# A change to a kernel

A Trainium2 kernel in raw Bass. Each change is traced through the code before it is run; then its result is given, and at the end why.

## The inputs

From the reference program:

~~~python
D_MODEL = 1024
BATCH = 1
SEQ = 1024
DEPTH = 1
DEC_BATCH = 8
DEC_SEQ = 1
PAST_LEN = 2048
PAGE_SIZE = 128
FFN_DIM = 2816
RWKV_HEADS = 8
RWKV_HEAD = 64
RWKV_DIM = RWKV_HEADS * RWKV_HEAD
DECAY_LORA = 64
ICLR_LORA = 64
GATE_LORA = 128
RWKV_PROJ = 3 * RWKV_DIM + DECAY_LORA + ICLR_LORA + GATE_LORA
LNX_EPS = 64e-5
MLA_HEADS = 8
QK_NOPE = 64
QK_ROPE = 32
V_HEAD = 64
Q_LORA = 768
KV_LORA = 256
CACHE_W = KV_LORA + QK_ROPE
MLA_SCALE = (QK_NOPE + QK_ROPE) ** -0.5
ROPE_BASE = 10000.0
Q_BLOCK = 128
MEM_TOKENS = 256
MEM_HEADS = 4
MEM_HEAD_DIM = 128
MEM_DIM = MEM_HEADS * MEM_HEAD_DIM
N_BRANCH = 3
IN_PROJ = RWKV_PROJ + Q_LORA + KV_LORA + QK_ROPE + MEM_DIM + N_BRANCH * D_MODEL
IN_SPLITS = (RWKV_PROJ,
             RWKV_PROJ + Q_LORA,
             RWKV_PROJ + Q_LORA + KV_LORA,
             RWKV_PROJ + Q_LORA + KV_LORA + QK_ROPE,
             RWKV_PROJ + Q_LORA + KV_LORA + QK_ROPE + MEM_DIM)
RMS_EPS = 1e-6
PAGE_POOL_SPARE = 4
~~~

The reference program's inputs, by name, type and shape:

~~~text
x_prompt: float32 [1, 1024, 1024]
x_sample: float32 [8, 1, 1024]
cache_mla: float32 [1, 160, 128, 288]
state_rwkv: float32 [1, 8, 8, 64, 64]
state_shift: float32 [1, 8, 1792]
cache_mem_k: float32 [1, 8, 256, 4, 128]
cache_mem_v: float32 [1, 8, 256, 4, 128]
page_table: int32 [8, 16]
mem_prompt: float32 [1, 256, 1024]
ffn1_pre: float32 [1, 1024]
ffn1_post: float32 [1, 1024]
ffn1_gate: float32 [1, 1024, 2816]
ffn1_up: float32 [1, 1024, 2816]
ffn1_down: float32 [1, 2816, 1024]
mix_pre: float32 [1, 1024]
mix_post: float32 [1, 1024]
w_in: float32 [1, 1024, 6432]
rwkv_mu: float32 [1, 1792]
rwkv_w0: float32 [1, 512]
rwkv_w2: float32 [1, 64, 512]
rwkv_a0: float32 [1, 512]
rwkv_a2: float32 [1, 64, 512]
rwkv_g2: float32 [1, 128, 512]
rwkv_k_k: float32 [1, 512]
rwkv_k_a: float32 [1, 512]
rwkv_r_k: float32 [1, 8, 64]
rwkv_lnx_g: float32 [1, 512]
rwkv_lnx_b: float32 [1, 512]
rwkv_w_o: float32 [1, 512, 1024]
mla_q_norm: float32 [1, 768]
mla_w_qb: float32 [1, 768, 768]
mla_kv_norm: float32 [1, 256]
mla_w_uk: float32 [1, 256, 8, 64]
mla_w_uv: float32 [1, 256, 8, 64]
mla_w_o: float32 [1, 512, 1024]
mem_norm: float32 [1, 1024]
mem_w_k: float32 [1, 1024, 512]
mem_w_v: float32 [1, 1024, 512]
mem_w_o: float32 [1, 512, 1024]
w_out: float32 [1, 1024, 1024]
ffn2_pre: float32 [1, 1024]
ffn2_post: float32 [1, 1024]
ffn2_gate: float32 [1, 1024, 2816]
ffn2_up: float32 [1, 1024, 2816]
ffn2_down: float32 [1, 2816, 1024]
~~~

## The kernel

This version passes the check below. Parts that the changes do not touch are left out, as marked.

~~~python
import numpy as np
import concourse.bass as bass
from concourse import mybir
from contextlib import ExitStack
F32 = mybir.dt.float32
ALU = mybir.AluOpType
ACT = mybir.ActivationFunctionType
AX = mybir.AxisListType
P = 128
D = 1024
DT = D // P
SEQ = 1024
DEC = 8
T = SEQ + DEC
NT = 3
TG = T // NT
FFN = 2816
FT = FFN // P
RMS_EPS = 1e-6
class Count:
    def __init__(self, k, name):
        self.sem = k.nc.alloc_semaphore(name=name)
        k.semaphores.append(self.sem)
        self.n = 0
    def up(self, instruction, by=1):
        instruction.then_inc(self.sem, by)
        self.n += by
        return self.n
# ... lines 29 to 32 left out
        before, k.semaphores = k.semaphores, []
# ... lines 34 to 54 left out
def load_x(k):
# ... lines 56 to 61 left out
    bank = [k.ps[s][:, :].rearrange("p (f t) -> p f t", f=4) for s in range(4)]
# ... lines 63 to 113 left out
def store_y(k, src):
# ... lines 115 to 120 left out
    bank = [k.ps[s][:, :].rearrange("p (f t) -> p f t", f=4) for s in range(4)]
# ... lines 122 to 182 left out
    def __init__(self, k, name, src, n, cols, half=1.0):
        self.k, self.src, self.n, self.cols, self.half = k, src, n, cols, half
# ... lines 185 to 190 left out
        self.act_s = Steps(k, name + "_squares", [("sq", f) for f in range(n)] + ["root"])
        self.dve_s = Steps(k, name + "_pairs", [("pair", i) for i in range(n // 2)] + ["sum", "inverse"])
        self.pe_s = Steps(k, name + "_sums", list(range(n // 2)) + ["spread"])
        self.chain = Count(k, name + "_inverse_chain")
    def columns(self, op):
        ins = op(self.k.rms_col[:, 0:self.full], self.sums[:, 0:self.full, :])
# ... lines 197 to 217 left out
        ins = self.columns(lambda out, x: self.k.nc.vector.reciprocal(out, out))
# ... lines 219 to 238 left out
def rms_norm(k, name, src, n, gain, dst=None, residual=None, half=1.0, cols=T, to_src=False, fetch=None):
# ... lines 240 to 246 left out
    with nc.Block() as block:
# ... lines 248 to 257 left out
        def add(eng, f):
            return eng.tensor_tensor(to[:, f, :], out[:, f, :], residual[:, f, :], ALU.add)
# ... lines 260 to 281 left out
def project(k, name, x, kt, w_dram, col0, n, out):
# ... lines 283 to 287 left out
    src = w_dram.rearrange("(f p) n -> p f n", p=P)
    def load(sp, s, i):
        sp.dma_start(w[:, s], src[:, :, bass.ds(col0 + i * P, P)]).then_inc(landed[s].sem, 16)
    with nc.Block() as block:
# ... lines 292 to 313 left out
        def _(act):
            act.sem_inc(stored.sem, 2 * NT)
# ... lines 316 to 323 left out
class Steps:
    def __init__(self, k, name, steps, primed=False):
        self.sem = k.nc.alloc_semaphore(name=name)
        k.semaphores.append(self.sem)
        self.steps, self.per, self.primed, self.at = list(steps), len(steps), primed, 0
    def prime(self, eng):
        eng.sem_inc(self.sem, self.per)
    def done(self, ins, step):
        assert self.steps[self.at % self.per] == step, (self.steps[self.at % self.per], step)
        self.at += 1
        ins.then_inc(self.sem, 1)
    def wait(self, eng, step, it=0, before=0):
        n = self.steps.index(step) + 1 + self.per * (int(self.primed) - before)
        eng.wait_ge(self.sem, it * self.per + n)
RH, RN = 8, 64
RD = RH * RN
RT = RD // P
RPROJ = 3 * RD + 64 + 64 + 128
RPT = RPROJ // P
CH = 64
# ... lines 344 to 355 left out
def rwkv_vectors(k):
# ... lines 357 to 364 left out
    pe_s = Steps(k, "vec_products", [(m, j) for j in J for m in "za"] + [("sum", j) for j in J])
    act_s = Steps(k, "vec_functions", ["tanh", "gate"] + [(m, j) for j in J for m in "sa"] +
                  [("root", j) for j in J] + [(m, j) for j in J for m in ("up", "down", "prev")])
    dve_s = Steps(k, "vec_elementwise", [(m, j) for j in J for m in ("sq",)] +
                  [("kn", j) for j in J] + [(m, j) for j in J for m in ("cum", "scaled")])
    chain = Count(k, "vec_chain")
# ... lines 371 to 375 left out
    with nc.Block() as block:
# ... lines 377 to 382 left out
        def _(pe):
# ... lines 384 to 398 left out
            act_s.wait(pe, ("a", RT - 1))
            for j in J:
                dve_s.wait(pe, ("sq", j))
# ... lines 402 to 433 left out
        def _(dve):
            def link(ins):
                chain.up(ins)
                dve.wait_ge(chain.sem, chain.n)
# ... lines 438 to 440 left out
                dve_s.done(nc.vector.tensor_tensor(k.A[:, 4 + j], kn[:, j], kn[:, j], ALU.mult), ("sq", j))
# ... lines 442 to 451 left out
            dve_s.wait(dve, ("kn", RT - 1))
# ... lines 453 to 464 left out
                link(nc.vector.tensor_tensor(a_[:, j, 0:SEQ], a_[:, j, 0:SEQ], down, ALU.mult))
                act_s.wait(dve, ("prev", j))
                dve_s.done(nc.vector.scalar_tensor_tensor(out=kn[:, j, 0:SEQ], in0=kn[:, j, 0:SEQ], scalar=-1.0,
                                                          in1=prev, op0=ALU.mult, op1=ALU.mult), ("scaled", j))
# ... lines 469 to 592 stand in the diff
                    if s == 1:
                        dve_s.wait(pe, ("state", 0), it)
# ... lines 595 to 683 stand in the diff
    names = "rwkvab"
    srcs = [k.C[:, 8:12], k.C[:, 0:4], k.C[:, 12:16], k.C[:, 16:20], k.A[:, 0:4], k.C[:, 4:8]]
    W = k.W[:, :, :].rearrange("p s c -> p (s c)")
    S = W[:, 0:2048].rearrange("p (i j) -> p i j", j=RN)
    tmp = W[:, 2048:4096].rearrange("p (i j) -> p i j", j=RN)
    rows = k.rwflat[0:DEC, 0:6 * RD].rearrange("p (m c) -> p m c", m=6)
# ... lines 690 to 695 left out
    turned = Count(k, "vectors_turned")
# ... lines 697 to 700 left out
    chain = Count(k, "step_chain")
# ... lines 702 to 709 left out
    state = k.io["state_rwkv"][0].rearrange("b h (x i) j -> (b h x) i j", x=2)
    state_out = k.io["wkv_sample"][0].rearrange("b h (x i) j -> (b h x) i j", x=2)
    with nc.Block() as block:
        @block.sync
        def _(sp):
            sp.dma_start(S, state).then_inc(state_landed.sem, 16)
            sp.wait_ge(copied.sem, 6)
            sp.dma_start(rows2, rows).then_inc(put.sem, 16)
# ... lines 718 to 727 left out
            sp.dma_start(state_out, S).then_inc(stored.sem, 16)
# ... lines 729 to 734 left out
        def _(pe):
            for m in range(6):
# ... lines 737 to 740 left out
                ins.then_inc(turned.sem, 1)
# ... lines 742 to 753 left out
        def _(act):
            nc.scalar.activation(srcs[1][:, :, SEQ:T], srcs[1][:, :, SEQ:T], ACT.Exp, scale=-DECAY)\
                .then_inc(decayed.sem, 1)
            for m in range(6):
                act.wait_ge(turned.sem, m + 1)
                nc.scalar.activation(rows[:, m], k.ps[m][0:DEC, :], ACT.Copy).then_inc(copied.sem, 1)
# ... lines 760 to 766 left out
        def _(dve):
            def link(ins):
                chain.up(ins)
                dve.wait_ge(chain.sem, chain.n)
# ... lines 771 to 782 left out
            nc.vector.tensor_tensor(S, S, tmp, ALU.add).then_inc(stepped.sem, 1)
            dve.wait_ge(stepped.sem, 1)
            link(nc.vector.tensor_tensor(tmp, S, over_rows(0), ALU.mult))
            nc.vector.tensor_reduce(o, tmp, AX.X, ALU.add).then_inc(stepped.sem, 1)
@stage
def rwkv_finish(k):
# ... lines 789 to 792 left out
    pe_s = Steps(k, "fin_sums", [(m, j) for j in J for m in ("mean", "bonus", "var", "g")])
    act_s = Steps(k, "fin_functions", [(m, j) for j in J for m in ("root", "g")])
    dve_s = Steps(k, "fin_elementwise", [(m, j) for j in J for m in ("rk", "centred", "done")])
    chain = Count(k, "fin_chain")
# ... lines 797 to 800 left out
    with nc.Block() as block:
# ... lines 802 to 842 left out
        def _(dve):
            def link(ins):
                chain.up(ins)
                dve.wait_ge(chain.sem, chain.n)
            for j in J:
# ... lines 848 to 850 left out
                for g in G:
                    nc.vector.scalar_tensor_tensor(out=o[:, j, grp(g)], in0=k.ps[g][:, 0:TG], scalar=-1.0 / RN,
                                                   in1=o[:, j, grp(g)], op0=ALU.mult, op1=ALU.add)\
                        .then_inc(chain.sem, 1)
                chain.n += NT
                dve.wait_ge(chain.sem, chain.n)
                dve_s.done(nc.vector.tensor_tensor(square, o[:, j], o[:, j], ALU.mult), ("centred", j))
                pe_s.wait(dve, ("bonus", j))
                for g in G:
                    nc.vector.tensor_tensor(out[:, j, grp(g)], k.ps[3 + g][:, 0:TG], v[:, j, grp(g)], ALU.mult)\
                        .then_inc(chain.sem, 1)
# ... lines 862 to 870 left out
                dve_s.done(nc.vector.tensor_tensor(out[:, j], out[:, j], k.gbuf[:, :], ALU.mult), ("done", j))
# ... lines 872 to 913 left out
def ffn_core(k, name, w_gate, w_up, w_down):
# ... lines 915 to 917 left out
    U = ("gu0", "gu1", "down")
# ... lines 919 to 925 left out
    pe_s = Steps(k, name + "_products", gu_steps + dn_steps, primed=True)
# ... lines 927 to 929 left out
    act_s = Steps(k, name + "_functions", steps_of(("sig", "hi")), primed=True)
    dve_s = Steps(k, name + "_sums", steps_of(("silu", "h", "lo")) + dn_steps, primed=True)
    first = Count(k, name + "_first_weights_high")
# ... lines 933 to 937 left out
    def load(sp, u, i):
# ... lines 939 to 1076 left out
class SplitWeights:
    def __init__(self, k, name, src, n):
        self.k, self.src, self.n = k, src, n
# ... lines 1080 to 1084 left out
    def load(self, sp, s, i):
# ... lines 1086 to 1111 left out
        ins = k.nc.tensor.matmul(out, parts[:, a, cols], k.XR[:, b, f, grp(g)],
                                 start=first and n == 0, stop=last and n == 2)
# ... lines 1114 to 1117 left out
    src = w_dram.rearrange("(f p) n -> p f n", p=P)
# ... lines 1119 to 1171 left out
def rwkv_project(k):
    nc = k.nc
    n = RPT
    src = k.io["w_in"][0].rearrange("(f p) n -> p f n", p=P)
# ... lines 1176 to 1182 left out
    chain = Count(k, "rwkv_mix_chain")
# ... lines 1184 to 1187 left out
    rows = k.C[0:DEC + 1, 16:18, :].rearrange("p a t -> p (a t)")[:, 0:RPROJ]
    rows_out = k.A[0:DEC + 1, 0:2, :].rearrange("p a t -> p (a t)")[:, 0:RPROJ]
    before = k.sq[:, 1, 0:RPT * DEC].rearrange("p (j b) -> p j b", b=DEC)
# ... lines 1191 to 1193 left out
    with nc.Block() as block:
# ... lines 1195 to 1229 left out
        def _(act):
# ... lines 1231 to 1246 left out
            for q in range(4):
                act.wait_ge(rows_ready.sem, q + 1)
                wide = min(4 * P, RPROJ - 4 * q * P)
# ... lines 1250 to 1300 left out
NOPE, ROPE, VH = 64, 32, 64
# ... lines 1302 to 1309 left out
MTOK = MEM // P
# ... lines 1311 to 1327 left out
    pe_s = Steps(k, "pe_products", ["key", "swap"] + [("rows", i) for i in range(NQ + 1)])
    act_s = Steps(k, "pe_copies", ["w", "key"] + [("rows", i) for i in range(NQ + 1)])
    dve_s = Steps(k, "pe_rotated", ["w", "cos", "sin", "key"])
# ... lines 1331 to 1404 left out
def prompt_attention(k, name, mla):
# ... lines 1406 to 1413 left out
    wide = VH if mla else P
# ... lines 1415 to 1426 left out
    blocks = [n // P for n in keys]
# ... lines 1428 to 1434 left out
    pe_s = Steps(k, name + "_products", [(s, x) for s in S2 for x in head_steps + (["swap"] if mla else []) + order],
                 primed=True)
    act_s = Steps(k, name + "_functions",
                  [(s, x) for s in S2 for x in head_steps + [y for y in order for y in
                   ([("exp", y[1])] if y[0] == "S" else [("T", y[1])] if y[0] == "T" else [("O", y[1])])]],
                  primed=True)
    dve_s = Steps(k, name + "_softmax",
                  [(s, x) for s in S2 for x in ["q"] + [(m, i) for i in range(nq) for m in ("max", "prob")]],
                  primed=True)
    pool_s = Steps(k, name + "_operands", [(x, s) for s in S2 for x in ("high", "low", "kv")]) if not mla else None
    chain = Count(k, name + "_chain")
    links = [0]
    per_chain = 2 * ((1 if mla else 0) + 2 * nq)
    with nc.Block() as block:
# ... lines 1449 to 1485 left out
        def _(pe):
            def settled():
                pe.sem_inc(k.settled.sem, 1)
            pe_s.prime(pe)
            with pe.Fori(0, heads // 2) as it:
                for s in S2:
# ... lines 1492 to 1528 left out
                    for m, i in order:
                        if m == "S":
# ... lines 1531 to 1536 left out
                            for b in range((keys[i] + 511) // 512):
                                n = min(512, keys[i] - 512 * b)
                                last = mla and b == (keys[i] - 1) // 512
# ... lines 1540 to 1553 left out
                        else:
# ... lines 1555 to 1557 left out
                            lo = VH * s if mla else 0
# ... lines 1559 to 1565 left out
        def _(act):
            act_s.prime(act)
            with act.Fori(0, heads // 2) as it:
                for s in S2:
# ... lines 1570 to 1581 left out
                    for m, i in order:
# ... lines 1583 to 1591 left out
                        else:
                            pe_s.wait(act, (s, ("O", i)), it)
                            lo = VH * s if mla else 0
                            at = bass.ds(it, 1) if mla else bass.ds(it * 2 + s, 1)
# ... lines 1596 to 1636 left out
def decode_attention(k):
# ... lines 1638 to 1645 left out
    turned = [k.ps[0:3], k.ps[3:6]]
# ... lines 1647 to 1653 left out
    rs = misc[:, 432:440]
# ... lines 1655 to 1675 left out
    pe_s = Steps(k, "dec_products", order, primed=True)
    act_s = Steps(k, "dec_copies", act_order, primed=True)
    dve_s = Steps(k, "dec_softmax", dve_order, primed=True)
    chain = Count(k, "dec_chain")
# ... lines 1680 to 1689 left out
    def pages(eng, it, s, part):
# ... lines 1691 to 1693 left out
        with eng.Fori(0, NPAGE // 4) as pair:
            at = []
# ... lines 1696 to 1702 left out
    with nc.Block() as block:
# ... lines 1704 to 1719 left out
        def _(pe):
            def settled():
                pe.sem_inc(k.settled.sem, 1)
# ... lines 1723 to 1800 left out
            for h in range(MH_):
                lo = (h % 2) * VH
# ... lines 1803 to 1814 left out
        def _(act):
            for j in range(4):
                set_pe.wait(act, ("wukT", j))
                dst = k.W[0:NOPE, 0, 512 * j:512 * (j + 1)]
# ... lines 1819 to 1889 left out
def memory_keys(k, gain):
# ... lines 1891 to 1895 left out
    rows = [k.C[:, 10, 0:MTOK * 512].rearrange("p (t c) -> p t c", t=MTOK), k.memV]
# ... lines 1897 to 1899 left out
    pe_s = Steps(k, "mem_turned", range(4))
    act_s = Steps(k, "mem_copied", range(4))
# ... lines 1902 to 1930 left out
    pe_s = Steps(k, "mem_multiplied", [(m, t) for m in range(2) for t in range(MTOK)] + ["kT0", "kT1"])
    act_s = Steps(k, "mem_rows", [(m, t) for m in range(2) for t in range(MTOK)] + ["kT0", "kT1"])
# ... lines 1933 to 1967 left out
def decode_memory(k):
# ... lines 1969 to 1977 left out
    rs = k.W[:, 1, 132:164]
    pe_s = Steps(k, "dm_products", ["q", "mT", "mB", "sum"] + [("o", b) for b in B8])
    act_s = Steps(k, "dm_copies", ["q", "exp"])
    dve_s = Steps(k, "dm_softmax", [("s", b) for b in B8] + ["mx", "diag", "sub", "rs", "out"])
# ... lines 1982 to 1984 left out
    chain = Count(k, "dm_chain")
    def rows(src, b):
        return src[0, b].rearrange("(t p) h c -> p t (h c)", p=P)
    with nc.Block() as block:
# ... lines 1989 to 2030 left out
        def _(dve):
            def link(ins):
                chain.up(ins)
                dve.wait_ge(chain.sem, chain.n)
# ... lines 2035 to 2057 left out
            dve_s.wait(dve, "rs")
# ... lines 2059 to 2063 left out
def merge(k):
# ... lines 2065 to 2075 left out
    pe_s = Steps(k, "merge_products", steps, primed=True)
    act_s = Steps(k, "merge_functions", work, primed=True)
    dve_s = Steps(k, "merge_sums", [x for m in work for x in ([m] if m[0] == "w" or m[0] == 0 else [("mult",) + m, m])],
                  primed=True)
    first = Count(k, "merge_first_weights_high")
# ... lines 2081 to 2092 left out
    with nc.Block() as block:
        @block.sync
        def _(sp):
# ... lines 2096 to 2100 left out
            def refill(j, last):
                for b in B3:
                    if b:
                        dve_s.wait(sp, ("w", b), j)
                        sp.sem_inc(k.settled.sem, 1)
                        load_gate(sp, b, j + 1)
                    pe_s.wait(sp, (b, NT - 1), j)
                    sp.sem_inc(k.settled.sem, 1)
                    load_out(sp, b, j + 1)
                if not last:
                    dve_s.wait(sp, ("w", 0), j)
                    sp.sem_inc(k.settled.sem, 1)
# ... lines 2113 to 2117 left out
        def _(pe):
            pe_s.prime(pe)
            pe.wait_ge(first_split.sem, 1)
            with pe.Fori(0, DT) as j:
                for b in B3:
                    dve_s.wait(pe, ("w", b), j, before=1 if b == 0 else 0)
                    pe.wait_ge(out_landed[b].sem, j * 16 + 16)
                    for g in G:
                        if b:
                            dve_s.wait(pe, (b - 1, g) if b == 1 else ("mult", b - 1, g), j)
                        else:
                            dve_s.wait(pe, ("mult", NB - 1, g), j, before=1)
# ... lines 2130 to 2137 left out
        def _(act):
            act.wait_ge(gate_landed[0].sem, 16)
            nc.scalar.activation(parts[0][:, 0, :], raw[0], ACT.Copy).then_inc(first.sem, 1)
            act_s.prime(act)
            def once(j, last):
                for m in work:
                    if m[0] == "w":
                        b = m[1]
                        if b:
                            act.wait_ge(gate_landed[b].sem, j * 16 + 16)
                            pe_s.wait(act, (b, NT - 1), j, before=1)
# ... lines 2149 to 2159 left out
                    else:
                        dve_s.wait(act, (NB - 1, g), j, before=1)
# ... lines 2162 to 2164 left out
        def _(dve):
            dve.wait_ge(first.sem, 1)
# ... lines 2167 to 2169 left out
            def once(j, last):
                for m in work:
# ... lines 2172 to 2185 left out
                    dve_s.done(nc.vector.tensor_tensor(t, t, x, ALU.mult), ("mult",) + m)
                    dve_s.wait(dve, ("mult",) + m, j)
                    dve_s.wait(dve, (b - 1, g), j)
                    dve_s.done(nc.vector.tensor_tensor(out, out, t, ALU.add), m)
            whole(dve, once)
def shape_constants():
    c = np.arange(P)
    s, t = c[:, None] % CH, np.arange(CH)[None, :]
    resets = np.broadcast_to((np.arange(SEQ) % CH != 0), (P, SEQ))
# ... lines 2195 to 2200 stand in the diff
    ang = (freqs[:, None] * pos[None, :]).astype(np.float64)
    i = np.arange(ROPE)
    perm = i[:, None] == (i[None, :] + half) % ROPE
    cos = np.concatenate([np.cos(ang), np.cos(ang)])
# ... lines 2205 to 2211 stand in the diff
           ("rwkv_r_k", RT), ("rwkv_lnx_g", RT), ("rwkv_lnx_b", RT), ("mla_q_norm", 6), ("mla_kv_norm", 2),
           ("mem_norm", DT)]
def build(nc, dram, outs):
    k = Kit()
    k.nc = nc
    k.semaphores = []
    k.io = {**dram, **outs}
    with ExitStack() as ctx:
        k.ctx = ctx
        def sb(name, shape):
            return ctx.enter_context(nc.sbuf_tensor(name, shape, F32))
        base = (nc.sbuf_base + 31) // 32 * 32
        sb("area", [P, (3 * DT + 4) * T + 18 * D + 8])
        def at(name, shape, first, dtype=F32):
            return nc.alloc_sbuf_tensor_at(name, shape, dtype, offset=base + 4 * first)
        k.A, k.B, k.C = at("A", [P, DT, T], 0), at("B", [P, DT, T], DT * T), at("C", [P, FT, T], 2 * DT * T)
        k.W = at("W", [P, 2, FT * P], (2 * DT + FT) * T)
        k.XR = at("XR", [P, 2, DT, T], DT * T, R32)
        k.hidR = at("hidR", [P, 2, 2, T], 3 * DT * T, R32)
        k.wR = at("wR", [P, 3, 2, 2 * D], (3 * DT + 4) * T, R32)
# ... lines 2232 to 2237 stand in the diff
        k.t6 = k.sq[:, :, :].rearrange("p a t -> p (a t)").rearrange("p (g t) -> p g t", g=2 * NT)
        k.ident, k.ones, k.headones = sb("ident", [P, P]), sb("ones", [P, P]), sb("headones", [P, P])
# ... lines 2240 to 2246 stand in the diff
        k.rw = k.rwflat[:, 0:2 * 1792].rearrange("p (s c) -> p s c", s=2)
        k.rowbuf = k.W[:, 1, 1024:1024 + T + 1]
        k.gbuf = k.W[:, 1, 0:T]
        k.gram_mask = k.gram[:, :].unsqueeze(1).to_broadcast([P, RT, 2 * CH])
# ... lines 2251 to 2257 stand in the diff
        k.ps = [psum[:, i, :] for i in range(8)]
        k.psw = [psum[:, 2 * i:2 * i + 2, :].rearrange("p b c -> p (b c)") for i in range(4)]
        k.h_spill = nc.dram_tensor("h_spill", [P, DT, T], F32).ap()
        k.t_scratch = nc.dram_tensor("t_scratch", [6, DEC, RD], F32).ap()
# ... lines 2262 to 2267 left out
        k.settled = Count(k, "products_may_start")
        k.u_low = nc.dram_tensor("u_low", [P, DT, T], F32).ap()
        k.memT = k.C[:, 12, 0:MH * MEM].rearrange("p (h t) -> p h t", h=MH)
        k.memV = k.C[:, 21, 0:MTOK * 512].rearrange("p (t c) -> p t c", t=MTOK)
        k.Bc = k.C[:, 2:22, :].rearrange("p a t -> p (a t)")[:, 0:4 * (NPAGE + 1) * CW]\
# ... lines 2273 to 2279 stand in the diff
            src = dram[name][0]
            if name == "rwkv_r_k":
                src = src.rearrange("h n -> (h n)")
            k.const_loads.append((v[name], src.rearrange("(f p) -> p f", p=P)))
            at += n
# ... lines 2285 to 2336 left out
~~~

## The check

Each version is built for the chip and then run in the instruction-level simulator with its race detector on. The run must end, and the outputs must be finite and agree with the reference within bounds. A version can fail by a data race, a semaphore race, a deadlock, NaN or inf, wrong values, a read of memory that it has not written, or a refusal by the build. The simulator fills memory that was never written with NaN and refuses most reads of bytes that still belong to an earlier tile.

## Change 1, to the kernel above

~~~diff
--- before.py
+++ after.py
@@ -469,124 +469,137 @@
 @stage
 def rwkv_scan(k):
     nc = k.nc
-    nhead = [(h, q) for h in range(RT) for q in range(2)]
-    R2 = range(2)
+    R2, H = range(2), range(RT)
     LV = [2, 4, 8, 16, 32]
-    W0, W1 = k.W[:, 0], k.W[:, 1]
-    base = [W0, W1]
-    def view(s, at, c):
-        return base[s][:, at:at + RT * c].rearrange("p (h c) -> p h c", h=RT)
-    AR = [view(s, 0, 128) for s in R2]
-    Bt = [view(s, 512, 64) for s in R2]
-    Kt = [view(s, 768, 64) for s in R2]
-    Vt = [view(s, 1024, 64) for s in R2]
-    G1 = [view(s, 1280, 128) for s in R2]
-    G2 = [view(s, 1792, 128) for s in R2]
-    X = k.rw
-    def wide(s, i, c=64):
-        return X[:, s, i * 256:i * 256 + RT * c].rearrange("p (h c) -> p h c", h=RT)
-    Vm = [view(s, 2304, 64) for s in R2]
-    Bm = [view(s, 2560, 64) for s in R2]
-    Km = [wide(s, 0) for s in R2]
-    NT_ = [wide(s, 1) for s in R2]
-    Tm = [wide(s, 2) for s in R2]
-    TT = [wide(s, 3) for s in R2]
-    Ym = [wide(s, 4) for s in R2]
-    Wm = [wide(s, 5) for s in R2]
-    Um = [wide(s, 6) for s in R2]
+    U5 = RT * P
+    sq_flat = k.sq[:, :, :].rearrange("p a t -> p (a t)")
+    units = [k.scan_w[:, i * U5:(i + 1) * U5] for i in range(15)] + \
+            [k.rwflat[:, i * U5:(i + 1) * U5] for i in range(8)] + \
+            [sq_flat[:, i * U5:(i + 1) * U5] for i in range(4)] + [k.rs[:, i * U5:(i + 1) * U5] for i in range(2)]
+    PER = 14
+    def wide(s, i):
+        return units[PER * s + i].rearrange("p (h c) -> p h c", h=RT)
+    def narrow(s, i, part):
+        return units[PER * s + i][:, part * 256:(part + 1) * 256].rearrange("p (h c) -> p h c", h=RT)
+    Bd = Yd = [wide(s, 0) for s in R2]
+    Kd = Nd = [wide(s, 1) for s in R2]
+    Ad = [wide(s, 2) for s in R2]
+    Vd = Ud = [wide(s, 3) for s in R2]
+    Td = [wide(s, 4) for s in R2]
+    Gd = [wide(s, 5) for s in R2]
+    Bmd = [wide(s, 6) for s in R2]
+    Kmd = [wide(s, 7) for s in R2]
+    Vmd = [wide(s, 8) for s in R2]
+    Sd = units[2 * PER].rearrange("p (h c) -> p h c", h=RT)
+    AR = [wide(s, 9) for s in R2]
+    Bt = Um = [narrow(s, 10, 0) for s in R2]
+    Vm = [narrow(s, 10, 1) for s in R2]
+    G1 = [wide(s, 11) for s in R2]
+    G2 = [narrow(s, 12, 0) for s in R2]
+    Tm = [narrow(s, 12, 1) for s in R2]
+    TT = [narrow(s, 13, 0) for s in R2]
+    Ym = Wm = [narrow(s, 13, 1) for s in R2]
     ST = k.ST
     bank = [[k.ps[4 * s + b][:, :] for b in range(4)] for s in R2]
+    stacked_ident = k.masks[:, 2, :]
     def half(b, lo, c):
         return b[:, lo:lo + RT * c].rearrange("p (h c) -> p h c", h=RT)
+    def blocks(op, out, *ins):
+        for q in R2:
+            rows = slice(64 * q, 64 * q + 64)
+            last = op(out[rows, :, 64 * q:64 * q + 64], *[x[rows] for x in ins])
+        return last
+    def copy(out, x):
+        return nc.scalar.activation(out, x, ACT.Copy)
+    turned_after = {2: 0, 4: 1}
     pe_s = Steps(k, "scan_products",
                  [(m, s) for s in R2 for m in ("gram", "turned")] +
                  [(m, s, l) for l in LV for m in ("Y", "Z") for s in R2] +
-                 [(m, s) for s in R2 for m in ("W", "U", "OS")], primed=True)
+                 [(m, s) for s in R2 for m in ("W", "U", "S", "O")], primed=True)
     act_s = Steps(k, "scan_copies",
-                  [("turned", s) for s in R2] + [("Y", s, l) for l in LV for s in R2] +
-                  [(m, s) for s in R2 for m in ("W", "U", "O")], primed=True)
+                  [("load", s) for s in R2] +
+                  [x for l in LV for x in [("Y", s, l) for s in R2] +
+                   ([("turned", turned_after[l])] if l in turned_after else [])] +
+                  [(m, s) for s in R2 for m in ("W", "U", "Ud", "O")], primed=True)
     dve_s = Steps(k, "scan_masks_and_sums",
-                  [("gram", s) for s in R2] + [("first", s) for s in R2] +
-                  [("T", s, l) for l in LV for s in R2] + [("state", s) for s in R2], primed=True)
+                  [("load", s) for s in R2] + [("gram", s) for s in R2] + [("first", s) for s in R2] +
+                  [(m, s, l) for l in LV for s in R2 for m in ("T", "Td")] +
+                  [(m, s) for s in R2 for m in ("state", "Sd")], primed=True)
     pool_s = Steps(k, "scan_operands", [("load", s) for s in R2] + [("level", s, l) for l in LV for s in R2])
-    load_c = Count(k, "scan_loads")
     zeroed = Count(k, "scan_zeroed")
     chain = Count(k, "scan_state_chain")
-    settled_at = Count(k, "scan_products_may_start")
     with nc.Block() as block:
         @block.gpsimd
         def _(pool):
             nc.gpsimd.memset(ST[:, :, :], 0.0).then_inc(zeroed.sem, 1)
+            nc.gpsimd.memset(k.scan_w[:, 0:9 * U5], 0.0).then_inc(zeroed.sem, 1)
+            pool.wait_ge(zeroed.sem, 5)
             with pool.Fori(0, NCH // 2) as it:
                 for s in R2:
-                    pe_s.wait(pool, ("OS", s), it, before=1)
+                    pe_s.wait(pool, ("O", s), it, before=1)
+                    at = bass.ds((it * 2 + s) * CH, CH)
+                    nc.gpsimd.tensor_copy(AR[s][:, :, 0:64], k.A[:, 0:4, at])
+                    nc.gpsimd.tensor_copy(AR[s][:, :, 64:128], k.C[:, 8:12, at])
+                    nc.gpsimd.tensor_copy(Bt[s], k.C[:, 4:8, at])
                     dve_s.wait(pool, ("state", s), it, before=1)
-                    at = bass.ds((it * 2 + s) * CH, CH)
-                    for src, dst in ((k.A[:, 0:4, at], AR[s][:, :, 0:64]), (k.C[:, 8:12, at], AR[s][:, :, 64:128]),
-                                     (k.C[:, 4:8, at], Bt[s]), (k.C[:, 12:16, at], Kt[s]),
-                                     (k.C[:, 16:20, at], Vt[s])):
-                        nc.gpsimd.tensor_copy(dst, src).then_inc(load_c.sem, 1)
-                    pool.wait_ge(load_c.sem, it * 10 + 5 * s + 5)
                     pool_s.done(nc.gpsimd.tensor_copy(k.decay_now[:, s:s + 1, :],
                                                       k.chunk_decay[:, bass.ds(it * 2 + s, 1), :]), ("load", s))
                 for l in LV:
                     for s in R2:
-                        dve_s.wait(pool, ("gram", s), it)
-                        if l > 2:
+                        if l == 2:
+                            dve_s.wait(pool, ("gram", s), it)
+                            pe_s.wait(pool, ("turned", s), it)
+                        else:
                             pe_s.wait(pool, ("Y", s, l // 2), it)
-                        pool_s.done(nc.gpsimd.tensor_tensor(NT_[s], G1[s][:, :, 0:64], k.level_mask[l], ALU.mult),
-                                    ("level", s, l))
+                        pool_s.done(nc.gpsimd.tensor_tensor(
+                            Nd[s].rearrange("p h (q c) -> p h q c", q=2),
+                            G1[s][:, :, 0:64].unsqueeze(2).to_broadcast([P, RT, 2, CH]), k.level_blocks[l], ALU.mult),
+                            ("level", s, l))
         @block.tensor
         def _(pe):
             pe_s.prime(pe)
-            pe.wait_ge(zeroed.sem, 1)
-            def settled():
-                pe.sem_inc(settled_at.sem, 1)
-            def mm(out, lhsT, rhs, start=True, stop=True, q=0):
-                return nc.tensor.matmul(out, lhsT, rhs, start=start, stop=stop)
-            def lane(t, h, q, lo=0, c=64):
-                return t[64 * q:64 * q + 64, h, lo:lo + c]
+            pe.wait_ge(zeroed.sem, 5)
+            mm = nc.tensor.matmul
             with pe.Fori(0, NCH // 2) as it:
                 for s in R2:
                     b = bank[s]
                     pool_s.wait(pe, ("load", s), it)
+                    act_s.wait(pe, ("load", s), it)
+                    dve_s.wait(pe, ("load", s), it)
                     act_s.wait(pe, ("O", s), it, before=1)
                     dve_s.wait(pe, ("state", s), it, before=1)
-                    settled()
-                    for h, q in nhead:
-                        mm(lane(half(b[0], 0, 128), h, q, 0, 128), lane(Bt[s], h, q), lane(AR[s], h, q, 0, 128))
-                    for h, q in nhead:
-                        mm(lane(half(b[1], 0, 128), h, q, 0, 128), lane(Kt[s], h, q), lane(AR[s], h, q, 0, 128))
-                    for h, q in nhead:
-                        ins = mm(lane(half(b[2], 0, 64), h, q), lane(AR[s], h, q), lane(Bt[s], h, q))
+                    for h in H:
+                        mm(half(b[0], 0, 128)[:, h], Bd[s][:, h], AR[s][:, h], start=True, stop=True)
+                    for h in H:
+                        mm(half(b[1], 0, 128)[:, h], Kd[s][:, h], AR[s][:, h], start=True, stop=True)
+                    for h in H:
+                        ins = mm(half(b[2], 0, 64)[:, h], Ad[s][:, h], Bt[s][:, h], start=True, stop=True)
                     pe_s.done(ins, ("gram", s))
-                    for src, dst in ((Vt[s], half(b[3], 0, 64)), (Bt[s], half(b[3], 256, 64)), (Kt[s], half(b[2], 256, 64))):
-                        if src is Kt[s]:
+                    for src, dst in ((Vd[s], half(b[3], 0, 64)), (Bd[s], half(b[3], 256, 64)), (Kd[s], half(b[2], 256, 64))):
+                        if src is Kd[s]:
                             dve_s.wait(pe, ("gram", s), it)
-                            settled()
-                        for h, q in nhead:
-                            ins = mm(lane(dst, h, q), lane(src, h, q), k.ident[64 * q:64 * q + 64, 64 * q:64 * q + 64])
+                        for h in H:
+                            ins = mm(dst[:, h], src[:, h], stacked_ident, start=True, stop=True)
                     pe_s.done(ins, ("turned", s))
                 for l in LV:
                     for s in R2:
-                        b = bank[s]
                         pool_s.wait(pe, ("level", s, l), it)
                         if l == 2:
                             dve_s.wait(pe, ("first", s), it)
                         else:
                             dve_s.wait(pe, ("T", s, l // 2), it)
-                        settled()
-                        for h, q in nhead:
-                            ins = mm(lane(half(b[0], 0, 64), h, q), lane(NT_[s], h, q), lane(Tm[s], h, q))
+                        for h in H:
+                            ins = mm(half(bank[s][0], 0, 64)[:, h], Nd[s][:, h], Tm[s][:, h], start=True, stop=True)
                         pe_s.done(ins, ("Y", s, l))
                     for s in R2:
-                        b = bank[s]
                         act_s.wait(pe, ("Y", s, l), it)
-                        settled()
-                        for h, q in nhead:
-                            mm(lane(half(b[1], 0, 64), h, q), lane(TT[s], h, q), lane(Ym[s], h, q))
-                        for h, q in nhead:
-                            ins = mm(lane(half(b[1], 256, 64), h, q), lane(Ym[s], h, q), lane(TT[s], h, q))
+                        if l > 2:
+                            dve_s.wait(pe, ("Td", s, l // 2), it)
+                        if l < LV[-1]:
+                            for h in H:
+                                mm(half(bank[s][1], 0, 64)[:, h], Td[s][:, h], Ym[s][:, h], start=True, stop=True)
+                        for h in H:
+                            ins = mm(half(bank[s][1], 256, 64)[:, h], Yd[s][:, h], TT[s][:, h], start=True, stop=True)
                         pe_s.done(ins, ("Z", s, l))
                 for s in R2:
                     b = bank[s]
@@ -595,89 +608,123 @@
                     else:
                         dve_s.wait(pe, ("state", 1), it, before=1)
                     act_s.wait(pe, ("turned", s), it)
-                    dve_s.wait(pe, ("T", s, LV[-1]), it)
-                    settled()
-                    for h, q in nhead:
-                        mm(lane(half(b[0], 0, 64), h, q), lane(AR[s], h, q), lane(ST, h, q), stop=False)
-                        ins = mm(lane(half(b[0], 0, 64), h, q), lane(G2[s], h, q), lane(Vm[s], h, q), start=False)
+                    for h in H:
+                        mm(half(b[0], 0, 64)[:, h], Ad[s][:, h], ST[:, h], start=True, stop=False)
+                        ins = mm(half(b[0], 0, 64)[:, h], Gd[s][:, h], Vm[s][:, h], start=False, stop=True)
                     pe_s.done(ins, ("W", s))
                     act_s.wait(pe, ("W", s), it)
-                    settled()
-                    for h, q in nhead:
-                        ins = mm(lane(half(b[1], 0, 64), h, q), lane(TT[s], h, q), lane(Wm[s], h, q))
+                    dve_s.wait(pe, ("Td", s, LV[-1]), it)
+                    for h in H:
+                        ins = mm(half(b[1], 0, 64)[:, h], Td[s][:, h], Wm[s][:, h], start=True, stop=True)
                     pe_s.done(ins, ("U", s))
                     act_s.wait(pe, ("U", s), it)
-                    settled()
-                    for h, q in nhead:
-                        mm(lane(half(b[3], 0, 64), h, q), lane(Bm[s], h, q), lane(Um[s], h, q), stop=False)
-                        mm(lane(half(b[3], 0, 64), h, q), lane(Km[s], h, q), lane(Vm[s], h, q), start=False)
-                    for h, q in nhead:
-                        o = lane(half(b[2], 0, 64), h, q)
-                        mm(o, lane(ST, h, q), lane(AR[s], h, q, 64), stop=False)
-                        mm(o, lane(Um[s], h, q), lane(G1[s], h, q, 64), start=False, stop=False)
-                        ins = mm(o, lane(Vm[s], h, q), lane(G2[s], h, q, 64), start=False)
-                    pe_s.done(ins, ("OS", s))
+                    for h in H:
+                        mm(half(b[3], 0, 64)[:, h], Kmd[s][:, h], Vm[s][:, h], start=True, stop=False)
+                        ins = mm(half(b[3], 0, 64)[:, h], Bmd[s][:, h], Um[s][:, h], start=False, stop=True)
+                    pe_s.done(ins, ("S", s))
+                    act_s.wait(pe, ("Ud", s), it)
+                    if s == 1:
+                        dve_s.wait(pe, ("Sd", 0), it)
+                    else:
+                        dve_s.wait(pe, ("Sd", 1), it, before=1)
+                    for h in H:
+                        o = half(b[2], 0, 64)[:, h]
+                        mm(o, Sd[:, h], AR[s][:, h, 64:128], start=True, stop=False)
+                        mm(o, Ud[s][:, h], G1[s][:, h, 64:128], start=False, stop=False)
+                        ins = mm(o, Vmd[s][:, h], G2[s][:, h], start=False, stop=True)
+                    pe_s.done(ins, ("O", s))
         @block.scalar
         def _(act):
             act_s.prime(act)
+            act.wait_ge(zeroed.sem, 5)
             with act.Fori(0, NCH // 2) as it:
                 for s in R2:
-                    b = bank[s]
-                    pe_s.wait(act, ("turned", s), it)
-                    nc.scalar.activation(Vm[s], half(b[3], 0, 64), ACT.Copy)
-                    nc.scalar.activation(Bm[s], half(b[3], 256, 64), ACT.Copy)
-                    act_s.done(nc.scalar.activation(Km[s], half(b[2], 256, 64), ACT.Copy), ("turned", s))
+                    pe_s.wait(act, ("O", s), it, before=1)
+                    at = bass.ds((it * 2 + s) * CH, CH)
+                    blocks(copy, Vd[s], k.C[:, 16:20, at])
+                    act_s.done(blocks(copy, Kd[s], k.C[:, 12:16, at]), ("load", s))
                 for l in LV:
                     for s in R2:
                         pe_s.wait(act, ("Y", s, l), it)
-                        act_s.done(nc.scalar.activation(Ym[s], half(bank[s][0], 0, 64), ACT.Copy), ("Y", s, l))
+                        if l > 2:
+                            pe_s.wait(act, ("Z", s, l // 2), it)
+                        y = half(bank[s][0], 0, 64)
+                        copy(Ym[s], y)
+                        act_s.done(blocks(copy, Yd[s], y), ("Y", s, l))
+                    if l in turned_after:
+                        s = turned_after[l]
+                        b = bank[s]
+                        copy(Vm[s], half(b[3], 0, 64))
+                        blocks(copy, Vmd[s], half(b[3], 0, 64))
+                        blocks(copy, Bmd[s], half(b[3], 256, 64))
+                        act_s.done(blocks(copy, Kmd[s], half(b[2], 256, 64)), ("turned", s))
                 for s in R2:
                     b = bank[s]
                     pe_s.wait(act, ("W", s), it)
-                    act_s.done(nc.scalar.activation(Wm[s], half(b[0], 0, 64), ACT.Copy), ("W", s))
+                    act_s.done(copy(Wm[s], half(b[0], 0, 64)), ("W", s))
                     pe_s.wait(act, ("U", s), it)
-                    act_s.done(nc.scalar.activation(Um[s], half(b[1], 0, 64), ACT.Copy), ("U", s))
-                    pe_s.wait(act, ("OS", s), it)
-                    act_s.done(nc.scalar.activation(k.C[:, 0:4, bass.ds((it * 2 + s) * CH, CH)],
-                                                    half(b[2], 0, 64), ACT.Copy), ("O", s))
+                    act_s.done(copy(Um[s], half(b[1], 0, 64)), ("U", s))
+                    act_s.done(blocks(copy, Ud[s], half(b[1], 0, 64)), ("Ud", s))
+                    pe_s.wait(act, ("O", s), it)
+                    act_s.done(copy(k.C[:, 0:4, bass.ds((it * 2 + s) * CH, CH)], half(b[2], 0, 64)), ("O", s))
         @block.vector
         def _(dve):
             dve_s.prime(dve)
+            nc.vector.memset(k.scan_w[:, 14 * U5:15 * U5], 0.0).then_inc(zeroed.sem, 1)
+            nc.vector.memset(k.rwflat[:, 0:8 * U5], 0.0).then_inc(zeroed.sem, 1)
+            nc.vector.memset(units[2 * PER], 0.0).then_inc(zeroed.sem, 1)
+            dve.wait_ge(zeroed.sem, 5)
+            def add(out, x):
+                return nc.vector.tensor_tensor(out, out, x, ALU.add)
             with dve.Fori(0, NCH // 2) as it:
+                for s in R2:
+                    pe_s.wait(dve, ("O", s), it, before=1)
+                    at = bass.ds((it * 2 + s) * CH, CH)
+                    blocks(nc.vector.tensor_copy, Bd[s], k.C[:, 4:8, at])
+                    dve_s.done(blocks(nc.vector.tensor_copy, Ad[s], k.A[:, 0:4, at]), ("load", s))
                 for s in R2:
                     b = bank[s]
                     pe_s.wait(dve, ("gram", s), it)
                     pool_s.wait(dve, ("load", s), it)
                     nc.vector.tensor_tensor(G1[s], half(b[0], 0, 128), k.gram_mask, ALU.mult)
-                    nc.vector.tensor_tensor(G2[s], half(b[1], 0, 128), k.gram_mask, ALU.mult)
+                    blocks(lambda o, x, m: nc.vector.tensor_tensor(o, x, m, ALU.mult),
+                           Gd[s], half(b[1], 0, 128)[:, :, 0:64], k.gram_mask[:, :, 0:64])
+                    nc.vector.tensor_tensor(G2[s], half(b[1], 0, 128)[:, :, 64:128], k.gram_mask[:, :, 64:128], ALU.mult)
                     dve_s.done(nc.vector.tensor_tensor(Tm[s], half(b[2], 0, 64), k.first_mask, ALU.mult),
                                ("gram", s))
                 for s in R2:
                     dve_s.wait(dve, ("gram", s), it)
                     nc.vector.tensor_tensor(TT[s], G1[s][:, :, 0:64], k.first_mask_t, ALU.mult).then_inc(chain.sem, 1)
-                    dve.wait_ge(chain.sem, it * 6 + 2 * s + 1)
-                    nc.vector.tensor_tensor(Tm[s], Tm[s], k.ident4, ALU.add).then_inc(chain.sem, 1)
-                    dve.wait_ge(chain.sem, it * 6 + 2 * s + 2)
-                    dve_s.done(nc.vector.tensor_tensor(TT[s], TT[s], k.ident4, ALU.add), ("first", s))
+                    dve.wait_ge(chain.sem, it * 8 + 3 * s + 1)
+                    add(Tm[s], k.ident4).then_inc(chain.sem, 1)
+                    dve.wait_ge(chain.sem, it * 8 + 3 * s + 2)
+                    add(TT[s], k.ident4).then_inc(chain.sem, 1)
+                    dve.wait_ge(chain.sem, it * 8 + 3 * s + 3)
+                    dve_s.done(blocks(nc.vector.tensor_copy, Td[s], TT[s]), ("first", s))
                 for l in LV:
                     for s in R2:
                         pe_s.wait(dve, ("Z", s, l), it)
-                        if l == 2:
-                            dve_s.wait(dve, ("first", s), it)
+                        dve_s.wait(dve, ("first", s) if l == 2 else ("Td", s, l // 2), it)
+                        z, zt = half(bank[s][1], 0, 64), half(bank[s][1], 256, 64)
+                        if l < LV[-1]:
+                            dve_s.done(add(Tm[s], z), ("T", s, l))
+                            add(TT[s], zt)
+                            dve_s.done(blocks(lambda o, x: add(o, x), Td[s], zt), ("Td", s, l))
                         else:
-                            dve_s.wait(dve, ("T", s, l // 2), it)
-                        nc.vector.tensor_tensor(Tm[s], Tm[s], half(bank[s][1], 0, 64), ALU.add)
-                        dve_s.done(nc.vector.tensor_tensor(TT[s], TT[s], half(bank[s][1], 256, 64), ALU.add),
-                                   ("T", s, l))
+                            for q in R2:
+                                rows = slice(64 * q, 64 * q + 64)
+                                dve_s.done(add(Td[s][rows, :, 64 * q:64 * q + 64], zt[rows]), (("T", "Td")[q], s, l))
                 for s in R2:
-                    pe_s.wait(dve, ("OS", s), it)
-                    nc.vector.tensor_tensor(ST[:, :, :], ST[:, :, :], half(bank[s][3], 0, 64), ALU.add)\
-                        .then_inc(chain.sem, 1)
-                    dve.wait_ge(chain.sem, it * 6 + s + 5)
+                    pe_s.wait(dve, ("S", s), it)
+                    dve_s.wait(dve, ("Sd", 1 - s), it, before=1 - s)
+                    add(ST[:, :, :], half(bank[s][3], 0, 64)).then_inc(chain.sem, 1)
+                    dve.wait_ge(chain.sem, it * 8 + s + 7)
                     dve_s.done(nc.vector.tensor_tensor(ST[:, :, :], ST[:, :, :],
                                                        k.decay_now[:, s, :].unsqueeze(2).to_broadcast([P, RT, RN]),
                                                        ALU.mult), ("state", s))
                     dve_s.wait(dve, ("state", s), it)
+                    pe_s.wait(dve, ("O", s), it)
+                    dve_s.done(blocks(nc.vector.tensor_copy, Sd, ST[:, :, :]), ("Sd", s))
 @stage
 def rwkv_sample_step(k):
     nc = k.nc
@@ -2195,6 +2242,8 @@
     strict, upto = s < t, s <= t
     masks = [(t % 2 == 0) & (s == t + 1), (s % 2 == 0) & (t == s + 1), s == t]
     masks += [(s // (2 * l) == t // (2 * l)) & (s % (2 * l) < l) & (t % (2 * l) >= l) for l in (2, 4, 8, 16, 32)]
+    own = (c[:, None, None] // CH) == np.arange(2)[None, :, None]
+    level_blocks = np.stack([m[:, None, :] & own for m in masks[3:]], 1)
     half = ROPE // 2
     freqs = np.float32(10000.0) ** (-np.arange(half, dtype=np.float32) / np.float32(half))
     pos = np.concatenate([np.arange(SEQ), np.full(DEC, PAST)]).astype(np.float32)
@@ -2205,7 +2254,7 @@
     sin = np.concatenate([-np.sin(ang), np.sin(ang)])
     causal = np.where(c[None, :] <= c[:, None], 0.0, NEG)
     out = {"c_cos": cos, "c_sin": sin, "c_perm": perm, "c_causal": causal, "c_ident": np.eye(P), "c_headones": (c[:, None] // RN) == (c[None, :] // RN), "c_resets": resets,
-           "c_gram": np.concatenate([strict, upto], 1), "c_masks": np.stack(masks, 1)}
+           "c_gram": np.concatenate([strict, upto], 1), "c_masks": np.stack(masks[:3], 1), "c_levels": level_blocks}
     return {name: np.ascontiguousarray(a, dtype=np.float32) for name, a in out.items()}
 VECTORS = [("ffn1_pre", DT), ("ffn1_post", DT), ("mix_pre", DT), ("mix_post", DT), ("ffn2_pre", DT),
            ("ffn2_post", DT), ("rwkv_mu", RPT), ("rwkv_w0", RT), ("rwkv_a0", RT), ("rwkv_k_k", RT), ("rwkv_k_a", RT),
@@ -2232,6 +2281,7 @@
         k.praw, k.pR = at("praw", [P, 2, D], (2 * DT + FT) * T), at("pR", [P, 2, 2, D], (2 * DT + FT) * T + 2 * D, R32)
         k.gateR = at("gateR", [P, 3, 2, D], (2 * DT + FT) * T, R32)
         k.w_o = at("w_o", [P, 3, 4 * P], (2 * DT + FT) * T + 6 * D)
+        k.scan_w = at("scan_w", [P, 15 * RT * P], (2 * DT + FT) * T)
         k.wraw = at("wraw", [P, 3, 2 * D], (3 * DT + 4) * T + 12 * D)
         k.rs, k.sq = sb("rs", [P, T]), sb("sq", [P, 2, T])
         k.t3 = k.sq[:, :, :].rearrange("p a t -> p (a t)")[:, 0:NT * TG].rearrange("p (g t) -> p g t", g=NT)
@@ -2240,7 +2290,7 @@
         k.eps_col, k.lnx_eps, k.mu_now = sb("eps", [P, 1]), sb("lnx_eps", [P, 1]), sb("mu_now", [P, 1])
         k.vec = sb("vec", [P, sum(n for _, n in VECTORS)])
         k.gram = sb("gram", [P, 2 * CH])
-        k.masks = sb("masks", [P, 8, CH])
+        k.masks, k.levels = sb("masks", [P, 3, CH]), sb("levels", [P, 5, 2, CH])
         k.ST, k.st_rows = sb("ST", [P, RT, RN]), sb("st_rows", [P, RT, RN])
         k.chunk_decay, k.decay_now = sb("chunk_decay", [P, NCH, RT]), sb("decay_now", [P, 2, RT])
         k.rwflat = k.A[:, 4:8, :].rearrange("p a t -> p (a t)")
@@ -2251,7 +2301,8 @@
         def over_pairs(i):
             return k.masks[:, i, :].unsqueeze(1).to_broadcast([P, RT, CH])
         k.first_mask, k.first_mask_t, k.ident4 = over_pairs(0), over_pairs(1), over_pairs(2)
-        k.level_mask = {l: over_pairs(3 + i) for i, l in enumerate((2, 4, 8, 16, 32))}
+        k.level_blocks = {l: k.levels[:, i].unsqueeze(1).to_broadcast([P, RT, 2, CH])
+                          for i, l in enumerate((2, 4, 8, 16, 32))}
         psum = ctx.enter_context(nc.psum_tensor("banks", [P, 8, 512], F32))
         k.psum_flat = psum[:, :, :].rearrange("p b c -> p (b c)")
         k.rms_col = sb("rms_col", [P, T // P + 1])[:, :]
@@ -2273,7 +2324,7 @@
             .rearrange("p (s g c) -> p s g c", s=4, g=NPAGE + 1)
         k.const_loads = [(k.causal[:, :], k.io["c_causal"]), (k.pages[:, :], k.io["page_table"].rearrange("b g -> (b g)").unsqueeze(0)),
                          (k.ident[:, :], k.io["c_ident"]), (k.headones[:, :], k.io["c_headones"]), (k.gram[:, :], k.io["c_gram"]),
-                         (k.masks[:, :, :], k.io["c_masks"])]
+                         (k.masks[:, :, :], k.io["c_masks"]), (k.levels[:, :, :, :], k.io["c_levels"])]
         at, v = 0, {}
         for name, n in VECTORS:
             v[name] = k.vec[:, at:at + n]
~~~

### Trace

1. Hunks in order.
 - Scan layout: per-head 64-row products become 128-row block-diagonal ones. `units` has 29 slices of `U5 = 512` words from `k.scan_w`, `k.rwflat`, `k.sq`, `k.rs`.
 - Steps lists: "OS" splits into "S" and "O"; "load", "Ud", "Td", "Sd" are added.
 - Pool: fewer copies, `load_c` gone, new level product, memsets on `zeroed`.
 - PE: `settled()` gone. ACT and DVE: block loads, deferred "turned" copies, chain 6 to 8 per trip.
 - Constants: `c_masks` cut to 3, new `c_levels` and `k.levels`. Build: `k.scan_w` added, `level_mask` becomes `level_blocks`.

2. Do the units fit? `k.scan_w` starts at (16+22)*1032 = 39216, the end of C, and holds 15*512 = 7680 words, ending at 46896. `area` has 28*1032 + 18432 + 8 = 47336. `rwflat` is 4128 words and 8 units take 4096; `sq` is 2064 and takes 2048; `rs` is 1032 and takes 1024. 15+8+4+2 = 29 and `Sd = units[28]`. For s=1, units 14..22 are the nine diagonal ones, 23..27 the dense ones. All fit without overlap.

3. Are off-diagonal blocks written before PE reads them? Pool clears units 0..8 and ST, DVE clears unit 14, `rwflat[:, 0:8 * U5]` (15..22) and 28. That is 2+3 = 5 increments, and pool, PE, ACT and DVE wait for 5, reachable only when all five land. Dense units 9..13 and 23..27 are written whole. Covered.

4. What else lives in those bytes? Earlier `X = k.rw` used only 3584 words of `rwflat`; A[:,4:8] receives squares in `rwkv_vectors`. The six `srcs` of the next stage lie in C and `k.A[:, 0:4]`. Whether `sq`, `rs` or the tail past W carries data across this stage is in left-out lines and cannot be settled here; the printed uses are scratch.

5. SBUF growth: masks drop 320 words, levels add 640, net 1280 B. Visible total: area 189344, rs+sq 12384, ident/ones/headones 1536, small columns 12, vec 106*4 = 424, gram 512, masks+levels 768+2560, ST pair 2048, decays 288, rms_col 36; sum 209912. A causal tile and page table of about 1 KiB are hidden, giving about 210.9 KB against about 212,800 bytes (about 208 KiB by the Trainium skill's SBUF page). It fits on what is printed, with about 2 KB spare; the hidden allocations leave the total open.

6. Constant shapes: `m[:, None, :] & own` is [128,1,64] & [128,2,1] = [128,2,64]; stacked on axis 1, [128,5,2,64], matching `k.levels` and its load. `k.masks[:, 2, :]` is still `s == t`. The level product has three free dims: in0 steps (128,0,1), counts (4,2,64). It is SBUF only, so legal on Pool as far as memory goes.

7. Step orders. PE emits gram0, turned0, gram1, turned1, then Y0,Y1,Z0,Z1 per level, then W,U,S,O per s; this matches its list. ACT: load0, load1, Y0, Y1 (turned0 after l=2, turned1 after l=4), then W,U,Ud,O. DVE: load, gram, first, T/Td alternating; at l=32 the q loop emits T then Td; then state, Sd. No assertion fires.

8. Chain numbers. Per trip 3+3+1+1 = 8. Trip 0: s=0 waits 1,2,3; s=1 waits 4,5,6; state waits 7, 8. Trip 5: 41..48. Trip 7: 57..64. Every increment is waited for before the next on the same chain.

9. Aliases, trip 0 and later. Bd=Yd: ACT writes Yd after PE ("Y",s,2), which follows turned(s), Bd's last reader, on PE. Matmuls complete in program order by the Trainium skill's tensor engine page. Kd=Nd: pool at l=2 waits ("turned", s). Nd's off-diagonal is G1 times 0, so Kd's zeros survive. Vd=Ud: Ud follows U. Bt=Um: Um follows U, Bt is rewritten after ("O",s). Ym=Wm: W's copy follows PE W, after Z32 read Ym. All are closed, on every trip, by the reload's wait for ("O", s) with `before=1`.

10. PSUM. Could deferring "turned" copies collide? ACT reads b2 and b3 during levels 2 and 4 while PE writes b0 and b1 and DVE reads b1. b3 is rewritten by S and b2 by O, both after PE's `act_s.wait(pe, ("turned", s), it)`. Y at l rewrites b0 after Z(l/2) waited for ACT's Y(l/2). Z at l rewrites b1 after ("Td", s, l//2), or after "first" at l=2. U rewrites b1 after Td32. The next gram waits ACT O and DVE state. No bank is shared concurrently.

11. Last level: Z writes only columns 256:512 and DVE adds `zt` to Td alone. U reads Td after ("Td",s,32). TT's l=16 update precedes Td16 on the FIFO DVE, and PE waits for Td16 before reading TT. Values hold.

12. State. W uses Ad and ST after state of the previous chunk. DVE updates ST after S, but O needs the old ST: it reads `Sd`, rewritten only after `pe_s.wait(dve, ("O", s), it)`. O0 on trip 0 reads the zeroed Sd. `dve_s.wait(dve, ("Sd", 1 - s), it, before=1 - s)` orders the ST add after the copy that read ST.

13. Cycle check. DVE state0 needs S0; O0 needs ACT Ud0 and the previous Sd1; Sd0 needs O0; W1 needs state0; O1 needs Sd0. At the top, loads need only the earlier O; PE gram0 needs loads and the old state0. No ring.

14. Algebra: Td^T Ym equals the old TT^T Ym per block; Yd^T TT, Nd^T Tm likewise. `Vd` against `stacked_ident` gives out[64q+t, i] = V[i,t], the old transpose. S sums Kmd·Vm and Bmd·Um, only reordered.

15. Removed `load_c`: may "load" arrive before AR and Bt land? The decay copy's completion needs all eight Q7 cores, and each core is strict FIFO by the Trainium skill, so each core's earlier copies precede. A detector less willing than that would report a race; the printed lines do not show one.

16. Removed `settled()`: each matmul now directly follows its waits. The waits remain on PE's own stream, so the ordering they express is unchanged. DVE and ACT use the same form here.

17. Partition-64 slices: outputs, PSUM inputs and masks all start at 64, one quadrant, so no mixed-quadrant DVE input arises.

18. Weighing: no fault is established. The riskiest new access is PE's read of AR and Bt under only the decay copy's increment, closed by per-core FIFO and all-core completion. Tight SBUF and unseen contents of `sq`/`rs` remain. The forecast is that it should pass.

Verdict before the run: it passes the check (chance of passing: 73 in 100).

### Result

The version passed the check.

## Why change 1 passed

A near version failed with a data race:

~~~text
RaceCondition: Serialization hazard (Pool instruction with Q7 core 4 reading SBUF partitions 64-79 then Pool instruction with Q7 core 0 reading SBUF partitions 64-79): the earlier instruction is Pool instruction #23 and engine Pool is only synchronized with Pool instructions through #20 when the current instruction issues; two Q7 cores both reading, or both writing, the same 16 SBUF partitions at the same time can corrupt data and hang the Pool engine (seen on trn2 hardware). Make the Pool engine wait for the earlier instruction's completion before it issues the current one.
Earlier instruction:
[cut]
~~~

From that version to this one (the hunks that bear on the fault; 6 others are left out):

~~~diff
--- before.py
+++ after.py
@@ -523,5 +523,5 @@
                   [(m, s) for s in R2 for m in ("W", "U", "Ud", "O")], primed=True)
     dve_s = Steps(k, "scan_masks_and_sums",
-                  [("gram", s) for s in R2] + [("first", s) for s in R2] +
+                  [("load", s) for s in R2] + [("gram", s) for s in R2] + [("first", s) for s in R2] +
                   [(m, s, l) for l in LV for s in R2 for m in ("T", "Td")] +
                   [(m, s) for s in R2 for m in ("state", "Sd")], primed=True)
@@ -542,6 +542,4 @@
                     nc.gpsimd.tensor_copy(AR[s][:, :, 64:128], k.C[:, 8:12, at])
                     nc.gpsimd.tensor_copy(Bt[s], k.C[:, 4:8, at])
-                    blocks(nc.gpsimd.tensor_copy, Bd[s], k.C[:, 4:8, at])
-                    blocks(nc.gpsimd.tensor_copy, Ad[s], k.A[:, 0:4, at])
                     dve_s.wait(pool, ("state", s), it, before=1)
                     pool_s.done(nc.gpsimd.tensor_copy(k.decay_now[:, s:s + 1, :],
@@ -554,6 +552,8 @@
                         else:
                             pe_s.wait(pool, ("Y", s, l // 2), it)
-                        pool_s.done(blocks(lambda o, x, m: nc.gpsimd.tensor_tensor(o, x, m, ALU.mult),
-                                           Nd[s], G1[s][:, :, 0:64], k.level_mask[l]), ("level", s, l))
+                        pool_s.done(nc.gpsimd.tensor_tensor(
+                            Nd[s].rearrange("p h (q c) -> p h q c", q=2),
+                            G1[s][:, :, 0:64].unsqueeze(2).to_broadcast([P, RT, 2, CH]), k.level_blocks[l], ALU.mult),
+                            ("level", s, l))
         @block.tensor
         def _(pe):
@@ -566,4 +566,5 @@
                     pool_s.wait(pe, ("load", s), it)
                     act_s.wait(pe, ("load", s), it)
+                    dve_s.wait(pe, ("load", s), it)
                     act_s.wait(pe, ("O", s), it, before=1)
                     dve_s.wait(pe, ("state", s), it, before=1)
@@ -678,4 +679,9 @@
             with dve.Fori(0, NCH // 2) as it:
                 for s in R2:
+                    pe_s.wait(dve, ("O", s), it, before=1)
+                    at = bass.ds((it * 2 + s) * CH, CH)
+                    blocks(nc.vector.tensor_copy, Bd[s], k.C[:, 4:8, at])
+                    dve_s.done(blocks(nc.vector.tensor_copy, Ad[s], k.A[:, 0:4, at]), ("load", s))
+                for s in R2:
                     b = bank[s]
                     pe_s.wait(dve, ("gram", s), it)
~~~

The place that could most easily have broken is the set of Pool instructions. In the near version Pool filled Bd and Ad with `blocks(nc.gpsimd.tensor_copy, ...)` and Nd with `blocks(lambda o, x, m: nc.gpsimd.tensor_tensor(...))`. `blocks` issues a second instruction on `slice(64, 128)`. Pool cores are counted from the operand's start partition, so there core 0 reads partitions 64-79, while in a full 128-partition instruction core 4 reads them. The message names that clash: #23 with core 4, then core 0, with Pool synchronized only through #20. Likely #23 is one of the full-height copies into AR or Bt, and the later instruction the second half of a `blocks` copy; the pair's operands were cut.

In the passing version every Pool instruction of `rwkv_scan` starts at partition 0: the two memsets, the AR, Bt and decay copies, and the level product, which writes both blocks at once through `k.level_blocks[l]`, whose zeros come from `own`. The half-height copies moved to DVE, `blocks(nc.vector.tensor_copy, Bd[s], ...)`, with PE held by `dve_s.wait(pe, ("load", s), it)`. The same core therefore always serves the same partitions. The deciding rule comes from the message; the GPSIMD page gives only the start-0 map.

On a chip. No chip run of this version is shown, and a pass in the simulator leaves that open.

The trace in hindsight. The deciding step should have been a check of Pool start partitions; no step makes it. Step 15 comes nearest: it relies on per-core FIFO and all-core completion, and the start partitions are unsaid. Step 6 calls the level product legal without noting why it is one instruction. Step 17 looks at 64-starts for DVE quadrants only.

Step 9 has a false detail, "after Z32 read Ym". At l=32 the line `if l < LV[-1]:` skips the product with Ym, and Z32 reads only Yd and TT, so Z16 is the last product to read Ym; PE's W still comes later, and the alias stays closed. Step 13's "loads need only the earlier O" is also false for Pool, whose "load" step waits for `dve_s.wait(pool, ("state", s), it, before=1)` as well; that state belongs to the trip before, so no ring follows.

Steps 4 and 5 rested on left-out lines: the contents of `sq` and `rs`, and the hidden allocations. The pass settles both for the simulator and build. Step 15's doubt about the decay copy's increment is settled for the checker only.

To carry over. When Pool work is split into half-height instructions beside full-height ones, check the start partition of each operand: two starts can put different Q7 cores on the same partitions at the same time unless Pool waits for the earlier instruction.
